# A change to a kernel

A Trainium2 kernel in raw Bass. Each change is traced through the code before it is run; then its result is given, and at the end why.

## The inputs

From the reference program:

~~~python
D_MODEL = 1024
BATCH = 1
SEQ = 512
DEPTH = 1
CONV_CH = D_MODEL
CONV_WIDTH = 31
N_HEADS = 16
HEAD_DIM = 64
ATTN_DIM = N_HEADS * HEAD_DIM
DILATION_GROUPS = ((128, 1), (512, 4), (2048, 16))
ATTN_BLOCK = 128
D_FF = 2816
FFN_CONV_WIDTH = 3
EPS = 1e-6
SPLITS = (2 * CONV_CH, 2 * CONV_CH + ATTN_DIM, 2 * CONV_CH + 2 * ATTN_DIM, 2 * CONV_CH + 3 * ATTN_DIM)
IN_COLS = 2 * CONV_CH + 3 * ATTN_DIM + 2 * D_MODEL
DEPTH_2 = 2
CHUNK = 64
Q_BLOCK = 128
N_MIXERS = 3
HEAD_DIM_2 = D_MODEL // N_HEADS
INNER = N_HEADS * HEAD_DIM_2
IDX_HEADS = 8
IDX_DIM = 64
TOPK_MAX = 256
DIFF_HEADS = N_HEADS // 2
DIFF_DIM = HEAD_DIM_2
ROPE_THETA = 10000.0
LN_EPS = 1e-5
RMS_EPS = 1e-5
ALPHA = (2.0 * DEPTH_2) ** 0.25
BETA = (8.0 * DEPTH_2) ** -0.25
A_IN = 4 * INNER + IDX_HEADS * IDX_DIM + IDX_HEADS + IDX_DIM
B_IN = 4 * INNER
C_IN = 4 * INNER
_drawn_inputs = setup_inputs
def setup_inputs(seed=0):
    out = dict(first_inputs(seed))
    for name, value in second_inputs(seed + 1).items():
        if name != "x":
            out[name + "_2"] = value
    return out
def setup_inputs(seed=0):
    import zlib
    import numpy as np
    out = dict(_drawn_inputs(seed))
    spreads = {}
    factors = {'gate_b': 8.0, 'conv_b': 3.847, 'q_norm_g': 3.914, 'k_norm_g': 3.407, 'ffn_conv_b': 3.867}
    for name, (base, spread) in spreads.items():
        noise = np.random.default_rng([zlib.crc32(name.encode()), seed]).standard_normal(out[name].shape)
        drawn = base * np.exp(spread * noise) if base else spread * noise
        out[name] = __import__('jax').numpy.asarray(drawn.astype(out[name].dtype))
    for name, factor in factors.items():
        out[name] = (out[name] * factor).astype(out[name].dtype)
    return out
~~~

## The kernel

This version passes the check below. Parts that the changes do not touch are left out, as marked.

~~~python
from contextlib import ExitStack
import math
import numpy as np
import concourse.bass as bass
from concourse import mybir
ALU = mybir.AluOpType
ACT = mybir.ActivationFunctionType
F32 = mybir.dt.float32
F32R = mybir.dt.float32r
I32 = mybir.dt.int32
P = 128
S = 512
D = 1024
KT = D // P
NT = S // P
# ... lines 16 to 91 left out
        return key[0], AFTER_SCORES[-1:]
    if key[0] in FIRST_HALVED and key[1] >= FIRST_HALVED[key[0]]:
        return key[0], AFTER_SCORES + AFTER_WEIGHTS
    return ("out_a", AFTER_SCORES + AFTER_WEIGHTS) if key[0] == "vb" else (None, ())
def slot_plan(plan):
    users = {s: -1 for s in range(3 + EXTRA)}
    slots, before = [], []
    for c, key in enumerate(plan):
        s = min((0, 1, 2) + more_slots(key)[1], key=lambda s: (users[s], s))
        slots.append(s)
        before.append(users[s] if users[s] >= 0 else None)
        users[s] = c
    return slots, before
def chunk_width(key):
    if key[0] == "down":
        a, b = GROUPS[key[1]]
        return (b - a) * P
    return CHUNK
LAG = 0.15
def through(tokens):
    return max([at for _, _, at in tokens], default=0.0)
class Engine:
    def __init__(self, sem):
        self.sem = sem
        self.count = 0
        self.time = 0.0
        self.reached = {}
        self.queue = []
    def wait(self, tokens):
        for sem, value, at in tokens:
            self.time = max(self.time, at)
            if self.reached.get(sem.name, 0) < value:
                self.reached[sem.name] = value
                self.queue.append(lambda e, s=sem, v=value: e.wait_ge(s, v))
    def run(self, fn, after=(), cost=0.1):
        self.wait(after)
        self.count += 1
        self.time += cost
        self.queue.append(lambda e: fn(e).then_inc(self.sem, 1))
        return (self.sem, self.count, self.time + LAG)
    def silent(self, fn, after=(), cost=0.0):
        self.wait(after)
        self.time += cost
        self.queue.append(fn)
    def play(self, e):
        for item in self.queue:
# ... lines 138 to 143 stand in the diff
        self.free = []
        self.open = False
        self.pending = False
    def release(self, tokens):
        self.free = tokens
        self.pending = False
class Block:
    def __init__(self, nc, ctx, io):
        self.nc = nc
        self.io = io
        base = nc.sbuf_base + 31 & ~31
        self.arena = ctx.enter_context(nc.sbuf_tensor("arena", [P, 212832 // 4], F32))
        K = 1024
        def at(name, kib, shape, dt=F32):
            return nc.alloc_sbuf_tensor_at(name, [P] + shape, dt, offset=base + int(kib * K))
        self.w_raw = [at(f"w_raw{i}", 4 * i, [CHUNK]) for i in range(3)]
        self.w_hi = [at(f"w_hi{i}", 12 + 4 * i, [CHUNK], F32R) for i in range(3)]
        self.w_lo = [at(f"w_lo{i}", 24 + 4 * i, [CHUNK], F32R) for i in range(3)]
        for i, a in enumerate((140, 148, 156, 164, 36)):
            self.w_hi.append(at(f"w_hi{3 + i}", a, [CHUNK], F32R))
            self.w_lo.append(at(f"w_lo{3 + i}", a + 4, [CHUNK], F32R))
        self.x_hi = at("x_hi", 44, [KT, S], F32R)
        self.x_lo = at("x_lo", 60, [KT, S], F32R)
        self.r0 = at("r0", 76, [KT, S])
        self.r0v = at("r0v", 76, [PAIRS, NT, P])
        self.r1 = at("r1", 92, [KT, S])
        self.r1v = at("r1v", 92, [PAIRS, NT, P])
        self.gates = at("gates", 108, [2 * KT, S])
        self.hid_hi = [at("hid0_hi", 108, [KT, S], F32R), self.x_hi]
        self.hid_lo = [at("hid0_lo", 124, [KT, S], F32R), self.x_lo]
        self.o_hi = at("o_hi", 108, [KT, S], F32R)
        self.o_lo = at("o_lo", 124, [KT, S], F32R)
        self.qi_both = [[at(f"qi_both{c}{a}", 108 + 4 * c + 2 * a, [S], F32R) for a in range(2)] for c in range(4)]
        self.ki_both = at("ki_both", 124, [S], F32R)
        self.ki_lo = at("ki_lo", 126, [S], F32R)
        self.score = at("score", 128, [1152])
        self.turned = [at(f"turned{s}", 136 + 2 * s, [S]) for s in range(2)]
        self.idle = [at(f"idle{s}", a, [S]) for s, a in enumerate((156, 158, 160, 162, 164, 133))]
        self.pad_lo = at("pad_lo", 156, [4, S + PAD])
        self.pad_hi = at("pad_hi", 140 - 8.5, [4, S + PAD])
        self.a_hi = at("a_hi", 140, [KT, S], F32R)
        self.a_lo = at("a_lo", 156, [KT, S], F32R)
        self.q_both = [[at(f"q_both{s}{a}", 140 + 8 * s + 2 * a, [S], F32R) for a in range(2)] for s in range(2)]
        self.k_both = [[at(f"k_both{s}{a}", 144 + 8 * s + 2 * a, [S], F32R) for a in range(2)] for s in range(2)]
        self.k_lo_first = [[at(f"k_lo_first{s}{a}", kib, [S], F32R) for a, kib in enumerate(pair)]
                           for s, pair in enumerate(((36, 38), (186, 194)))]
# ... lines 190 to 199 left out
        self.v_hl = at("v_hl", 176, [NT, 2, P], F32R)
        self.raw = [at(f"raw{s}", 180 + 2 * s, [S]) for s in range(2)]
        self.tok_raw = [at(f"tok_raw{j}", a, [NT, 2 * P]) for j, a in enumerate((180, 40))]
        self.soft = at("soft", 180, [1280])
        self.ident_r = at("ident_r", 185, [P], F32R)
        self.never_r = at("never_r", 185.5, [P], F32R)
        self.never = at("never", 186, [P])
        self.half = [at(f"half{s}", 184 + 2 * s, [S]) for s in range(2)]
        self.cos = at("cos", 184, [S])
        self.sin = at("sin", 186, [S])
        self.alibi = [at(f"alibi{s}", 188 + 2 * s, [S]) for s in range(2)]
        self.stick = at("stick", 188, [1280])
        self.select = at("select", 188, [1280])
        self.tmp = [at(f"tmp{s}", 192 + 2 * s, [S]) for s in range(2)]
        self.shift = [at(f"shift{k}", 188 + k, [HALF]) for k in range(KT)]
        self.vec = at("vec", 196, [NVEC])
        self.ident = at("ident", 198, [P])
        self.tri = at("tri", 198.5, [P], F32R)
        self.full = at("full", 199, [P], F32R)
        self.small = at("small", 199.5, [384])
        self.ext = [at(f"ext{s}", 201 + 2 * s, [S]) for s in range(3)]
        assert 207 * K <= 212832
        self.n_small = 0
        self.rope_set = [(self.raw[j], self.turned[j], self.ext[1 + j]) for j in range(2)] + [self.idle[0:3], self.idle[3:6]]
        psum = [Bank(ctx.enter_context(nc.psum_tensor(f"bank{i}", [P, S], F32))) for i in range(8)]
        self.psum = psum
        self.ring = psum[0:7]
        self.sbank = psum[3:5]
        self.tbank = psum[5:7]
        self.obank = psum[7]
        self.n_ring = 0
        def sem(name):
            return ctx.enter_context(nc.semaphore(name))
        self.pe = Engine(sem("pe_done"))
        self.act = Engine(sem("act_done"))
        self.dve = Engine(sem("dve_done"))
        self.pool = Engine(sem("pool_done"))
        self.sp = Engine(sem("sp_unused"))
        self.sem = sem
        self.dma_sems = {}
        self.plan = chunk_plan()
        self.phase_done = {}
        self.slots, self.slot_before = slot_plan(self.plan)
        self.n_dma = self.n_split = self.n_used = 0
        self.chunk_in = {}
        self.chunk_hi = {}
        self.chunk_lo = {}
# ... lines 247 to 252 stand in the diff
        self.due = []
        self.n_due = 0
        self.n_streams = 0
        self.beside = None
    def load(self, slot, out, in_, after=()):
        if slot not in self.dma_sems:
            self.dma_sems[slot] = [self.sem("dma_" + slot), 0]
        entry = self.dma_sems[slot]
        entry[1] += 16
        self.sp.silent(lambda e: e.dma_start(out, in_).then_inc(entry[0], 16), after, 0.1)
        self.dma_time = max(self.dma_time, self.sp.time) + max(0.5, out.shape[0] * size(out) * 4 / 340e3)
        return (entry[0], entry[1], self.dma_time + 2.0)
# ... lines 265 to 271 stand in the diff
            return e.transpose(out, in_, ident)
# ... lines 273 to 293 stand in the diff
        ready = through(after)
        by_act = max(self.act.time, ready) + size(out) * 0.00086
# ... lines 296 to 302 stand in the diff
        by_pool = max(self.pool.time, ready) + size(out) * 0.00225
        return (self.v_tt if by_dve < by_pool else self.p_tt)(out, a, b, op, after)
    def load_tables(self, which):
        self.act.silent(lambda e: e.add_instruction(mybir.InstLoadActFuncSet(
            act_func_set_id=which, name=self.nc.get_next_instruction_name(), engine=e.engine)))
    def cols(self, n):
        a = self.n_small
        self.n_small += n
        assert self.n_small <= 384
        return self.small[:, a:a + n]
    def v(self, name, j=0, n=1):
        a, w = VEC[name]
        assert j + n <= w
        return self.vec[:, a + j:a + j + n]
    def bank(self):
        while True:
            banks = [b for b in self.ring if not b.open and not b.pending]
            if banks:
                b = min(banks, key=lambda b: through(b.free))
                self.pe.wait(b.free)
                return b
            self.pop()
    def bank_soon(self):
        while all(b.open or b.pending or through(b.free) > self.pe.time for b in self.ring):
            yield 0.2
        b = self.bank()
        b.pending = True
        return b
    def acquire(self, b):
        self.need(lambda: not b.pending)
        self.pe.wait(b.free)
    def start(self, steps, time=None):
        self.resume(self.pe.time if time is None else time, steps)
    def resume(self, time, steps):
        self.now = time
        wait = next(steps, None)
        if wait is not None:
            self.n_due += 1
            due = time + wait if isinstance(wait, (int, float)) else max(time, through(wait))
            self.due.append((due, self.n_due, steps))
    def pop(self):
        first = min(self.due, key=lambda d: d[0:2])
        self.due.remove(first)
        assert first[0] < self.pe.time + 200
        self.resume(first[0], first[2])
    def pace(self):
        while self.due and min(d[0] for d in self.due) <= self.pe.time:
# ... lines 350 to 356 left out
    def know(self, table, key):
        while key not in table:
            yield 0.3
        return table[key]
# ... lines 361 to 363 left out
    def tick(self):
        self.pace()
        while self.beside is not None and self.dve.time < self.pe.time + 0.5:
# ... lines 367 to 381 left out
    def loads(self):
        while self.n_dma < len(self.plan):
            c = self.n_dma
            if c >= 3:
                yield [(yield from self.know(self.chunk_hi, c - 3))] + (yield from self.know(self.chunk_lo, c - 3))
# ... lines 387 to 392 left out
        after = [self.chunk_hi[c - 3]] + self.chunk_lo[c - 3] if c >= 3 else []
        self.chunk_in[c] = self.load(f"w{s}", self.w_raw[s][:, 0:w], self.io["weights"][c, :, 0:w], after)
        self.n_dma += 1
    def splits(self):
        while self.n_split < len(self.plan):
            c = self.n_split
            after = [(yield from self.know(self.chunk_in, c))]
            if self.slots[c] >= 3:
                scores, weights = yield from self.know(self.phase_done, more_slots(self.plan[c])[0])
                after += yield from self.know(scores if self.slots[c] in AFTER_SCORES else weights, HEADS - 1)
            if self.slot_before[c] is not None:
                after.append((yield from self.know(self.chunk_done, self.slot_before[c])))
# ... lines 405 to 408 left out
    def split(self, c, after):
# ... lines 410 to 414 left out
        for n in range(2):
            part = slice(w // 2 * n, w // 2 * (n + 1))
            behind = self.pool.time > self.now + 1.0 and self.dve.time < self.now + 0.3
# ... lines 418 to 454 left out
    def two_tiles(self, keys, hi, lo, ready, evict, n_k=KT, known=None, late=(), may=None, used=None):
        cs, bs = [], []
        def begin(key):
# ... lines 458 to 460 left out
        for key in keys:
            begin(key)
# ... lines 463 to 471 left out
        for key in late:
# ... lines 473 to 477 left out
            begin(key)
# ... lines 479 to 513 left out
    def move_values(self, src, out, t, scale, after):
        if t % 2 and scale is None:
            return self.v_copy(out, src, after)
        if t % 2:
            return self.v_ts(out, src, scale[:, t:t + 1], None, ALU.mult, after=after)
        if scale is None:
            return self.a_op(out, src, ACT.Copy, after)
        return self.a_op(out, src, ACT.Identity, after, scale=scale[:, t:t + 1])
    def values(self, name, ready, v_all, out_ready, scale, own=()):
        for half in range(2):
            moved, banks = [], []
            for c4 in range(4):
                c = self.take((name, 4 * half + c4))
                for j in range(2):
                    k = 2 * c4 + j
                    for t in range(NT):
# ... lines 530 to 535 left out
                        end = j == 1 and t == NT - 1
# ... lines 537 to 539 left out
                        if k == KT - 1:
# ... lines 541 to 546 left out
                            if t == NT - 1:
# ... lines 548 to 560 left out
    def half_values(self, name, x_ready, v_all):
# ... lines 562 to 564 left out
        for n, order in enumerate(orders):
            banks = {}
            for k, half, t in order:
# ... lines 568 to 574 left out
                end = k % 2 == 1 and t == NT - 1
# ... lines 576 to 578 left out
                if k == KT - 1:
# ... lines 580 to 582 left out
                    free = [tok for p in range(4) for tok in self.got(x_ready, (4 * half + p, n))]
                    done = self.move_values(src, v_all[:, 4 * half:4 * half + 4, t, :], t, None, [tok] + free)
                    b.release([done])
                    moved[half].append(done)
                    if t == NT - 1:
# ... lines 588 to 590 left out
    def column_sums(self, b, col, acc, start, last, after, tiles=range(NT)):
# ... lines 592 to 596 left out
    def rsqrt(self, m, y, t, ready):
        tok = self.v_ts(y.bitcast(I32), m.bitcast(I32), -0.5, MAGIC, ALU.mult, ALU.add, [ready])
        for _ in range(3):
            tok = self.v_tt(t, y, y, ALU.mult, [tok])
            tok = self.v_stt(t, t, -0.5, m, ALU.mult, ALU.mult, [tok])
            tok = self.v_stt(y, t, 1.5, y, ALU.add, ALU.mult, [tok])
        return tok
    def spread(self, b, y, after, tiles=range(NT)):
# ... lines 605 to 609 left out
    def rms(self, acc, ready, eps, y):
        yield ready
        b = yield from self.bank_soon()
        tok = self.column_sums(b, 0, acc, True, True, ready)
        yield [tok]
        m, t = self.stat_m, self.stat_t
        tok = self.v_ts(m, b.ap[:, 0:NT], 1.0 / D, eps, ALU.mult, ALU.add, [tok])
        b.release([tok])
        tok = self.rsqrt(m, y, t, tok)
# ... lines 619 to 621 left out
    def parts(self, hi, lo, src, ready, after=(), scale=None):
# ... lines 623 to 633 left out
    def stacked(self, tiles, src, ready, scale=1.0, low=None, slot=0):
# ... lines 635 to 649 left out
    def stacked_pair(self, p, j, src, ready, scale=1.0):
# ... lines 651 to 657 left out
    def zero_rows(self, tiles, after):
        self.k_lo = tiles
        self.zeros_ready = []
        for pair in tiles:
            for a in range(2):
                out = pair[a][:, :].bitcast(F32)
                self.zeros_ready.append(self.pool.run(lambda e, out=out: e.memset(out, 0.0), after, 0.3))
    def constants(self):
# ... lines 666 to 671 left out
        self.pair_m, self.pair_y, self.pair_t = self.cols(16), self.cols(16), self.cols(16)
        self.row_min = [self.cols(NT) for _ in range(2)]
        self.row_sum = [self.cols(NT) for _ in range(2)]
        self.row_inv = [self.cols(NT) for _ in range(2)]
        self.top8 = [self.cols(8) for _ in range(NT)]
        self.wi = self.cols(NT * IDX_HEADS)
# ... lines 678 to 682 left out
    def scaled_constants(self):
        w = self.v("conv_w", 0, KT * TAPS)
        self.conv_w_ready = self.v_ts(w, w, 0.5, None, ALU.mult, after=[self.vec_in])
        self.gate_b_ready = self.v_ts(self.half_gate_b, self.v("gate_b", 0, 2 * KT), 0.5, None, ALU.mult, after=[self.vec_in])
        self.q_g_ready = self.v_ts(self.neg_q_g, self.v("q_norm_g"), -0.125, None, ALU.mult, after=[self.vec_in])
    def load_x(self, j, after=()):
        return self.load(f"x{j}", self.r1[:, 2 * j:2 * j + 2, :], self.io["x"][:, 2 * j:2 * j + 2, :], after)
    def first_norm(self):
# ... lines 691 to 746 left out
        def squares():
            sums[0] = self.a_op(acc[:, :], self.r1[:, 0, :], ACT.Square, [x_in[0]])
            for k in range(1, KT):
                sq = self.tmp[k % 2][:, :]
                after = [x_in[k], (yield from self.know(sums, max(k - 2, 0)))]
# ... lines 752 to 758 left out
        def add(k, sq, t):
            yield [t]
            before = yield from self.know(sums, k - 1)
# ... lines 762 to 765 left out
        def norm():
            tok = yield from self.know(sums, KT - 1)
# ... lines 768 to 782 left out
    def glu_evict(self, key, b, tok):
# ... lines 784 to 788 left out
        wide = yield from self.know(self.wide_ready, "h")
        th = self.tmp[c % 2][:, :]
        free = (yield from self.know(self.glu_done, c - 2)) if c >= 2 else wide
        yield [tok] + free + wide
        t = self.v_tt(th, b.ap[:, :], self.wide_inv[:, :], ALU.mult, [tok] + free + wide)
# ... lines 794 to 801 left out
    def conv(self):
# ... lines 803 to 805 left out
        for c in range(KT):
            while c not in self.glu_done or through(self.glu_done[c]) > max(self.pe.time, self.dve.time) + 0.5:
# ... lines 808 to 811 left out
            for w in range(TAPS):
# ... lines 813 to 815 left out
                if w == 0:
                    last[0] = self.v_ts(out, src, tap, self.v("conv_b", c), ALU.mult, ALU.add,
                                        self.glu_done[c] + [self.conv_w_ready] + self.pads_ready)
                elif w == 1:
                    last[1] = self.v_ts(out, src, tap, None, ALU.mult, after=odd_free)
# ... lines 821 to 826 left out
            self.start(self.conv_square(c, even, sq_acc[:, :], done), self.pe.time)
# ... lines 828 to 845 left out
    def gate_evict(self, key, b, tok):
# ... lines 847 to 849 left out
        self.gate_slot[g] = slot
        out = self.gates[:, slot, :]
        after = [tok] + (yield from self.know(self.wide_ready, "h"))
        for j in range(4):
            if 131.5 + (j + 1) * 2.1172 > 108 + 2 * slot and 131.5 + j * 2.1172 < 110 + 2 * slot:
                after += yield from self.pad_known(4 + j)
        yield after
        t = self.v_tt(out, b.ap[:, :], self.wide_inv[:, :], ALU.mult, after)
        b.release([t])
        yield [t]
        self.gate_ready[g] = self.a_op(out, out, ACT.Tanh, [t, self.gate_b_ready], scale=0.5, bias=self.half_gate_b[:, g:g + 1])
    def head_columns(self, kind, pp):
        while pp and 2 * pp - 1 not in self.qk_ready:
            yield "idle"
        banks = []
        for half in range(2):
            c = self.take((kind, pp, half))
            wh, wl = self.w_hi[self.slots[c]], self.w_lo[self.slots[c]]
            for n in range(2):
                if half == 0:
                    banks.append(self.bank())
                    banks[n].open = True
                b = banks[n]
                for i in range(4):
                    k = 4 * half + i
                    cols = slice(2 * P * i, 2 * P * (i + 1))
                    for j in range(2):
                        last = k == KT - 1
                        signal = last and j == 1 or n == 1 and i == 3 and j == 1
                        toks = slice((2 * n + j) * P, (2 * n + j + 1) * P)
                        out = b.ap[:, 2 * P * j:2 * P * (j + 1)]
                        x_hi, x_lo = self.x_hi[:, k, toks], self.x_lo[:, k, toks]
                        again = j == 1
                        self.mm(out, x_hi, wh[:, cols], k == 0 and j == 0, False, self.h_ready[k] + [self.got(self.chunk_hi, c)],
                                resumed=again)
                        self.mm(out, x_lo, wh[:, cols], False, False, resumed=again)
                        tok = self.mm(out, x_hi, wl[:, cols], False, last, self.got(self.chunk_lo, c), signal=signal,
                                      resumed=again)
                    if k == KT - 1:
                        b.open = False
                        b.pending = True
                        self.start(self.head_rows(kind, pp, n, b, tok))
                    if n == 1 and i == 3:
                        self.chunk_done[c] = tok
                    self.tick()
                    yield
    def head_rows(self, kind, pp, n, b, tok):
# ... lines 897 to 922 stand in the diff
            part = raw[:, S * i:S * (i + 1)].rearrange("p (h d) -> p h d", d=64)
            scale = y[:, 8 * i:8 * i + 8].rearrange("p (h o) -> p h o", o=1).to_broadcast([P, 8, 64])
            done.append(self.tt(part, part, scale, ALU.mult, [tok, t1] + self.first_rows))
        self.norm_done = done
        toks = []
        for a in range(2):
            toks += yield from self.turn_rows(2 * pp + a, j, a, done)
        self.turned_rows[j] = toks
    def turn_rows(self, p, j, a, ready):
        yield ready + (yield from self.slot_free(p))
        b = yield from self.bank_soon()
        for t in range(NT):
            tok = self.turn(b.ap[:, t * P:(t + 1) * P], self.tok_raw[j][:, t, a * P:(a + 1) * P], self.ident[:, :], ready,
                            signal=t == NT - 1)
        self.start(self.turned_pair(p, j, b, tok), self.now)
        return [tok]
    def turned_pair(self, p, j, b, tok):
        g = self.neg_q_g if j == 0 else self.v("k_norm_g")
        toks = yield from self.stacked_pair(p, j, b.ap, [tok, self.q_g_ready], g)
        b.release(toks)
        self.half_ready[(p, j)] = toks
        if (p, 1 - j) in self.half_ready:
            self.qk_ready[p] = self.half_ready[(p, 0)] + self.half_ready[(p, 1)]
    def slot_free(self, p):
        return (yield from self.know(self.s_done, 2 * p - 3)) if p >= 2 else []
    OFF = (0, 128, 384, 768)
    KOFF = (0, 512, 1024, 896)
    def score_tile(self, h, i, b, off, start, signal):
        p = h // 2
        q, k, k_lo = self.q_both[p % 2][h % 2], self.k_both[p % 2][h % 2], self.k_lo[p % 2][h % 2]
        n = P * (i + 1)
        rows = slice(i * P, (i + 1) * P)
        out = b.ap[:, off:off + n]
        self.mm(out, q[:, rows], k[:, 0:n], start, False)
        return self.mm(out, q[:, rows], k_lo[:, 0:n], False, True, signal=signal)
    def soft_min(self, h, i, b, off, tok):
        s = h % 2
        n = P * (i + 1)
        pr = self.prob[s][:, self.OFF[i]:self.OFF[i] + n]
        bias, ready = self.bias(h, i)
        src = b.ap[:, off:off + n]
        low = self.row_min[s][:, i:i + 1]
        def fn(e):
            return e.tensor_tensor_reduce(pr, src, bias, 1.0, 3e38, ALU.add, ALU.min, low)
        return self.dve.run(fn, [tok] + ready + self.t_done.get(h - 2, []), 0.07 + n * 0.00106)
    def soft_exp(self, h, i, tok):
# ... lines 969 to 972 left out
    def scores_a(self, h):
# ... lines 974 to 978 left out
        t3 = self.soft_min(h, 3, b0, 0, k3)
        b0.release([t3])
# ... lines 981 to 984 left out
        t2 = self.soft_min(h, 2, b1, 0, k2)
# ... lines 986 to 988 left out
        def steps():
            for i, t in ((3, t3), (2, t2), (0, t0)):
# ... lines 991 to 993 left out
    def scores_b(self, h):
# ... lines 995 to 1002 left out
        def steps():
            yield [t1]
            yield from self.know(self.exps[h], 0)
# ... lines 1006 to 1009 left out
            inv = self.dve.run(lambda e: e.reciprocal(self.row_inv[s], self.row_sum[s]), exps)
# ... lines 1011 to 1017 left out
    def turn_keys(self, h, j, b, off, signal):
        ready = self.got(self.p_ready, h)
        for i in range(j, NT):
            src = self.prob[h % 2][:, self.OFF[i] + j * P:self.OFF[i] + (j + 1) * P]
            n = off + (i - j) * P
            tok = self.turn(b.ap[:, n:n + P], src, self.ident[:, :], [ready[i]], signal=signal and i == NT - 1)
# ... lines 1024 to 1026 left out
        after = [tok] + self.pv_done.get(h - 1, [])
# ... lines 1028 to 1032 left out
        t2 = self.v_tt(lo, b.ap[:, 0:n], hi.bitcast(F32), ALU.subtract, after + [t])
# ... lines 1034 to 1054 left out
    def split_v(self, p, v_all):
        after = (yield from self.know(self.v_ready, p)) + self.pv_done.get(2 * p - 1, [])
# ... lines 1057 to 1063 left out
        for hi, lo, src, t in his:
# ... lines 1065 to 1103 left out
    def ripe(self, tokens, banks):
        if tokens is None or any(b.pending for b in banks):
            return math.inf
        return max([through(tokens)] + [through(b.free) for b in banks])
    def weave(self, streams, total=None, reserve=0, slack=0, ahead=None):
# ... lines 1109 to 1111 left out
        while waiting:
# ... lines 1113 to 1117 left out
            if times[n] > self.pe.time:
# ... lines 1119 to 1138 left out
    def heads(self, v_all, *amounts):
        b0, b1 = self.sbank
        t0, t1 = self.tbank
        def weights(h):
            if all((h, j) in self.pt_ready for j in range(NT)) and h // 2 in self.v_split:
                return [t for j in range(NT) for t in self.pt_ready[(h, j)]] + self.v_split[h // 2]
# ... lines 1145 to 1153 left out
                self.weigh(h, self.pt_hi, self.pt_lo, lambda j: self.got(self.pt_ready, (h, j)), self.obank)
                self.n_heads += 1
        def scoring():
            for h in range(HEADS):
                yield lambda: (self.may_score(h), [b0, b1])
                self.before_scores(h)
                self.scores_a(h)
                yield lambda: ([], [b0])
                self.scores_b(h)
        self.in_heads = True
        self.weave([weighing(), scoring()], *amounts)
        self.in_heads = False
    def may_score(self, h):
        bias = [self.bias(h, i)[1] for i in range(NT)]
        if h // 2 in self.qk_ready and None not in bias and (h < 2 or h - 2 in self.t_done):
            return [t for ts in bias for t in ts] + self.qk_ready[h // 2]
    def fetch_alibi(self, h):
        if h < HEADS and h not in self.alibi_in:
            s = h % 2
            self.alibi_in[h] = self.load(f"alibi{s}", self.alibi[s][:, :], self.io["alibi"][h], self.bias_used.get(h - 2, []))
    def first_mixers(self):
        self.glu_done, self.pad_free, self.conv_done = {}, {}, {}
        self.gate_slot, self.gate_ready, self.n_gates = {}, {}, 0
        self.v_ready = {}
        self.reset_heads("attn_out")
        self.alibi_in = {}
        self.half_o = [self.half[0], self.half[0]]
        self.need(lambda: self.full_ready is not None)
        self.half_free = {a: [self.tri_ready, self.full_ready] for a in range(2)}
        self.fetch_alibi(0)
        self.fetch_alibi(1)
        self.h_used = {}
        def ready(k):
            return self.h_ready[k]
        self.beside = self.conv()
        glu = [(n, c) for c in range(KT) for n in ("aval", "agate")]
        for _ in self.two_tiles(glu[0:2], self.h, self.hl, ready, self.glu_evict):
            pass
        for _ in self.tiles(glu[2:], self.h, self.hl, ready, self.glu_evict):
            pass
        self.ring = self.psum
        for _ in self.values("v", ready, self.r1v, lambda: self.h_ready[KT - 1] + self.wide_ready["h"], self.h_inv):
            pass
        def pads():
            toks = []
            for c in range(4):
# ... lines 1200 to 1206 stand in the diff
            for key in gate_order()[:-2]:
                if key[0] == "gate":
                    yield from self.tiles([key], self.h, self.hl, ready, self.gate_evict)
                elif key[2] == 0:
                    yield from self.head_columns(*key[0:2])
            yield from self.two_tiles(gate_order()[-2:], self.h, self.hl, ready, self.gate_evict, used=self.h_used)
            yield from self.two_tiles([("attn_out", 0), ("attn_out", 1)], self.h, self.hl, lambda k: self.got(self.os_ready, k),
                                      self.attn_evict, KT, self.os_ready, [("attn_out", 2)], lambda: True)
        self.ring = self.psum[0:3]
        self.dense = work()
        self.in_heads = True
        self.n_filled = 0
        self.pt_free = pads
        self.bias = lambda h, i: (self.alibi[h % 2][:, 384 - P * i:S], [self.alibi_in[h]] if h in self.alibi_in else None)
        self.before_scores = lambda h: self.fetch_alibi(h + 1)
        self.o_out = lambda p: (self.r1[:, p, :], self.v_split[p])
        self.finish = self.first_o
        self.heads(self.r1v, 32 * KT + 24, 0, 8)
        self.fill(1000)
    def first_o(self, p):
        h_used = yield from self.know(self.h_used, p)
        self.os_ready[p] = yield from self.parts(self.x_hi[:, p, :], self.x_lo[:, p, :], self.r1[:, p, :], self.o_ready[p],
                                                 h_used)
    def attn_evict(self, key, b, tok):
        g = KT + key[1]
        after = [tok, (yield from self.know(self.gate_ready, g))]
        yield after
        gt = self.gates[:, self.gate_slot[g], :]
        t = self.v_stt(gt, gt, 1.0, b.ap[:, :], ALU.add, ALU.mult, after)
        b.release([t])
        self.y_b[key[1]] = t
    def first_out(self):
        x_in = [self.load_x(j, self.got(self.os_ready, 2 * j) + self.got(self.os_ready, 2 * j + 1)) for j in range(4)]
        a_ready = {}
        def conv_norm():
            for c in range(KT):
                yield from self.pad_known(c)
            bank, bt, _ = yield from self.rms(self.ext[2][:, :], [self.conv_sq], 1e-6, self.stat_y)
            yield [bt]
            for k in range(KT):
                t = self.v_stt(self.r0[:, k, :], self.r0[:, k, :], self.v("conv_norm_g", k), bank.ap[:, :], ALU.mult, ALU.mult,
                               [bt, self.conv_done[k]])
                if k == KT - 1:
                    bank.release([t])
                self.start(conv_silu(k, t), self.now)
                yield 1.45
        def conv_silu(k, t):
            r = self.r0[:, k, :]
            th = self.ext[k % 2][:, :]
            after = [t] + ((yield from self.know(th_free, k - 2)) if k >= 2 else [])
# ... lines 1257 to 1269 left out
        def conv_evict(key, b, tok):
# ... lines 1271 to 1274 left out
            t = self.v_stt(gb, gb, 2.0, ga, ALU.mult, ALU.add, [t, (yield from self.know(self.y_b, c))])
# ... lines 1276 to 1290 left out
        def square(c, x, t):
# ... lines 1292 to 1294 left out
            else:
                before = yield from self.know(self.sq_tok, c - 1)
# ... lines 1297 to 1305 left out
    def feed_forward(self):
        wide = self.ext[0][:, :]
        def norm():
            tok = yield from self.know(self.sq_tok, KT - 1)
# ... lines 1310 to 1317 left out
        def up_evict(key, b, tok):
# ... lines 1319 to 1323 left out
            after = [tok] + (yield from self.know(self.wide_ready, "h2"))
            if i >= 2:
                after += yield from self.know(buf_free, i - 2)
# ... lines 1327 to 1337 left out
            val = yield from self.know(z_used, i)
# ... lines 1339 to 1382 left out
    def rope(self, j, b, tok, scale, rows):
        raw, sh, out = self.rope_set[j]
        free = self.rope_free.get(j, [])
        r = slice(0, rows)
        t = self.a_op(raw[r, :], b.ap[r, :], ACT.Copy, [tok] + free, scale=scale)
        yield [t]
        for q in range(rows // 32):
            a, o = 32 * q, 32 * (q ^ 1)
            moved = self.load(f"turn{j}", sh[a:a + 32, :], raw[o:o + 32, :], [t] + free + self.hid_used)
        t1 = self.v_stt(out[r, :], b.ap[r, :], scale, self.cos[r, :], ALU.mult, ALU.mult, [tok, t, self.cos_in] + free)
        b.release([t1])
        yield [moved, self.sin_in]
        t2 = self.p_tt(sh[r, :], sh[r, :], self.sin[r, :], ALU.mult, [moved, self.sin_in])
        yield [t1, t2]
        return self.v_tt(out[r, :], out[r, :], sh[r, :], ALU.add, [t1, t2])
    def index_evict(self, key, b, tok):
        kind, c = key
        if kind == "qi":
            j = (1, 2, 3, 0)[c]
            if j == 0:
                yield from self.know(self.qi_ready, "ki")
# ... lines 1404 to 1413 left out
        src = self.rope_set[0][2][0:64, :]
        t1 = self.a_op(self.ki_both[0:64, :], src, ACT.Copy, [t] + self.hid_used)
        t2 = self.a_op(self.ki_both[64:128, :], src, ACT.Copy, [t] + self.hid_used)
        yield [t1]
        hi = self.ki_both[0:64, :].bitcast(F32)
        t3 = self.v_tt(self.ki_lo[0:64, :], src, hi, ALU.subtract, [t, t1] + self.hid_used)
        t4 = self.v_tt(self.ki_lo[64:128, :], src, hi, ALU.subtract, [t, t1])
        self.rope_free[0] = [t2, t4]
        self.qi_ready["ki"] = [t1, t2, t3, t4]
    def index_weights(self, wcol, tw):
        yield [tw]
        wb = yield from self.bank_soon()
        for q in range(NT):
            done = self.turn(wb.ap[:, 64 * q:64 * q + 64], wcol[64:128, q * P:(q + 1) * P], self.ident[64:128, 64:128], [tw],
                             signal=q == NT - 1)
        yield [done]
        for q in range(NT):
            self.wi_ready = self.v_ts(self.wi[:, IDX_HEADS * q:IDX_HEADS * (q + 1)], wb.ap[:, 64 * q:64 * q + IDX_HEADS],
# ... lines 1432 to 1434 left out
    def index_scores(self):
        t0 = self.v_fill(self.score[:, :], 0.0, self.hid_used)
        for i in range(1, NT):
            a = self.SOFF[i] + P * i
            t0 = self.v_fill(self.score[0:64, a + 64:a + P], -BIG, [t0])
        tok = {i: t0 for i in range(1, NT)}
# ... lines 1441 to 1443 left out
        def add(n, i, hd, b, t):
            w = P * (i + 1)
            rel = self.rel[n % 4][:, 0:w]
            free = (yield from self.know(rel_free, n - 4)) if n >= 4 else []
            t = self.a_op(rel, b.ap[:, 0:w], ACT.Relu, [t] + free, scale=0.125)
# ... lines 1449 to 1475 left out
    def choose(self):
        tok = dict(self.score_done)
        for _ in range(K_TOP // 8):
            for i in (3, 2, 1):
                src = self.score[:, self.SOFF[i]:self.SOFF[i] + P * (i + 1)]
                top = self.top8[i]
                tok[i] = self.dve.run(lambda e, top=top, src=src: e.max(top, src), [tok[i]], 0.07 + size(src) * 0.00104)
                yield
            for i in (3, 2, 1):
                src = self.score[:, self.SOFF[i]:self.SOFF[i] + P * (i + 1)]
                top = self.top8[i]
                tok[i] = self.dve.run(lambda e, top=top, src=src: e.match_replace(src, top, src, GONE), [tok[i]],
                                      0.07 + size(src) * 0.00104)
                yield
        for i in (1, 2, 3):
            src = self.score[:, self.SOFF[i]:self.SOFF[i] + P * (i + 1)]
            out = self.select[:, self.OFF[i]:self.OFF[i] + P * (i + 1)]
            self.select_ready[i] = [self.v_ts(out, src, -1e38, BIG, ALU.is_gt, ALU.mult, [tok[i]])]
# ... lines 1494 to 1496 left out
        after = [tok] + self.x_ready[p]
# ... lines 1498 to 1503 left out
    def gated(self, p):
        o = self.r0[:, p, :]
        after = self.o_ready[p] + [(yield from self.know(self.gate_ready, p))]
        yield after
        t = self.tt(o, o, self.r1[:, p, :], ALU.mult, after)
        after = [t for j in (0, 1) for t in self.rope_free.get(j, [])] if p >= 6 else []
        toks = yield from self.parts(self.o_hi[:, p, :], self.o_lo[:, p, :], o, [t], after)
        self.os_ready[p] = toks
    def sparse_mixer(self):
# ... lines 1513 to 1531 left out
        def evict(key, b, tok):
# ... lines 1533 to 1537 left out
            yield from (self.know(done, (p - 1, j)) if p else self.know(self.qi_ready, 0 if j else 3))
# ... lines 1539 to 1553 left out
        self.pt_free = lambda: self.know(self.rope_free, 3)
# ... lines 1555 to 1562 left out
    def mix_evict(self, key, b, t, halves=(0, 1)):
# ... lines 1564 to 1580 left out
        else:
            before = yield from self.know(u_sq, (c - 1, halves[0]))
# ... lines 1583 to 1599 left out
    def half_norm(self, half, u_ready, u_sum, u_sq, g, bias, finish, paces):
        end = (KT - 1, half)
        t_u = yield from self.know(u_sum, end)
        t_q = yield from self.know(u_sq, end)
# ... lines 1604 to 1609 left out
        t = self.column_sums(b, NT, self.ext[2], False, True, [t_q], tiles)
        yield [t]
        t1 = self.v_ts(mu, b.ap[:, 2 * half:2 * half + 2], 1.0 / D, None, ALU.mult, after=[t])
        t2 = self.v_ts(m, b.ap[:, NT + 2 * half:NT + 2 * half + 2], 1.0 / D, None, ALU.mult, after=[t])
# ... lines 1614 to 1616 left out
        t = self.v_ts(m, m, 0.0, 4e-5, ALU.max, ALU.add, [t])
        t = self.rsqrt(m, y, s, t)
# ... lines 1619 to 1642 left out
        t2 = self.v_stt(lo, u, bias, hi.bitcast(F32), ALU.add, ALU.subtract, [t1])
        self.x_ready[(k, half)] = [t1, t2]
    def result(self, k, half, g, bias, rates, shifts, tok):
# ... lines 1646 to 1648 left out
        after = [tn] + ((yield from self.know(self.shift_used, k)) if half else [])
# ... lines 1650 to 1665 left out
    def z_tiles(self, h):
# ... lines 1667 to 1672 left out
        for j in (1, 3, 2, 0):
# ... lines 1674 to 1679 left out
            if j == 3:
                out = banks[1].ap.rearrange("p (a c) -> p a c", a=NT)[:, ::3, :]
# ... lines 1682 to 1688 left out
    def softplus(self, h, zs):
        soft = self.soft
        free = (yield from self.know(self.sp_ready, h - 1)) if h else []
        self.soft_read = {}
        for n, (o, src, t) in enumerate(zs):
            yield [t] + free
            self.start(self.softplus_piece(h, n, o, src, t, free), self.now)
    def softplus_piece(self, h, n, o, src, t, free):
        so = self.soft[:, o:o + src.shape[1]]
        t1 = self.v_ts(so, src, 40.0, None, ALU.min, after=[t] + free)
        yield [t1]
        t2 = self.a_op(so, so, ACT.Exp, [t1])
        t2 = self.a_op(so, so, ACT.Ln, [t2], bias=1.0)
        yield [t2]
        t3 = self.v_tt(so, src, so, ALU.max, [t2])
        self.z_read[h] = self.z_read.get(h, []) + [t3]
        if n == 1:
            self.start(self.softplus_both(h, [t3] + self.soft_tail), self.now)
        self.soft_tail = [t3]
        after = [t3] + ((yield from self.know(self.sums_done, h - 1)) if h else [])
        hi, lo = self.sp_hi[:, o:o + src.shape[1]], self.sp_lo[:, o:o + src.shape[1]]
# ... lines 1710 to 1712 left out
        t2 = self.tt(lo, so, hi.bitcast(F32), ALU.subtract, after + [t])
# ... lines 1714 to 1718 left out
    def softplus_both(self, h, after):
        yield after
        t = self.tt(self.both[:, :], self.soft[:, 1152:1280], self.soft[:, 896:1024], ALU.add, after)
        toks = yield from self.parts(self.both_hi[:, :], self.both_lo[:, :], self.both[:, :], [t],
                                     [(yield from self.know(self.sums_done, h - 1))[0]] if h else [])
        self.sp_parts(h, 3, toks + [t])
    def stick_sums(self, h):
# ... lines 1726 to 1729 left out
        for j in (0, 1, 3, 2):
            for j2 in range(j, NT if j >= 2 else NT - 1):
# ... lines 1732 to 1736 left out
                last = j2 == NT - 1
# ... lines 1738 to 1746 left out
        def steps():
# ... lines 1748 to 1751 left out
            for o, w, src, tok, b, js in pieces:
                after = [tok] + ((yield from self.know(self.pv_done, h - 1)) if h else [])
                yield after
                self.start(piece(o, w, src, after, b, js, ready), self.now)
            yield from self.know(ready, 2)
            yield from self.know(ready, 1)
            self.a_ready[h] = ready
        def piece(o, w, src, after, b, js, ready):
# ... lines 1760 to 1764 left out
            t3 = self.tt(lo, st, hi.bitcast(F32), ALU.subtract, [t2] + after)
            for j in js:
                ready[j] = [t1, t3]
        self.start(steps())
    def stick_gate(self, p, b, tok):
        g, s = self.r1[:, p, :], self.ext[1 + p % 2][:, :]
        after = [tok] + self.x_ready[(p, 1)] + ([(yield from self.know(self.gate_ready, p - 2))] if p >= 2 else [])
        yield after
        t1 = self.v_ts(s, b.ap[:, :], -1.0, 40.0, ALU.mult, ALU.min, after)
        yield [t1]
        t2 = self.a_op(g, b.ap[:, :], ACT.Copy, after + [t1], scale=-1.0)
# ... lines 1776 to 1895 left out
def fixed_inputs():
    slopes = np.float32(2.0) ** (np.float32(-8.0) * np.arange(1, HEADS + 1, dtype=np.float32) / np.float32(HEADS))
# ... lines 1898 to 1907 left out
    inv = np.float32(1.0) / (np.float32(10000.0) ** (np.arange(0, 64, 2, dtype=np.float32) / np.float32(64)))
    ang = np.arange(S, dtype=np.float32)[:, None] * inv[None, :]
# ... lines 1910 to 1975 left out
def kernel(**inputs):
# ... lines 1977 to 1989 left out
    io = {name: nc.dram_tensor("in_" + name, a.shape, F32, kind="ExternalInput").ap() for name, a in arrays.items()}
# ... lines 1991 to 1995 left out
~~~

## The check

Each version is built for the chip and then run in the instruction-level simulator with its race detector on. The run must end, and the outputs must be finite and agree with the reference within bounds. A version can fail by a data race, a semaphore race, a deadlock, NaN or inf, wrong values, a read of memory that it has not written, or a refusal by the build. The simulator fills memory that was never written with NaN and refuses most reads of bytes that still belong to an earlier tile. The race detector takes semaphore waits and drains, with what follows from them, as order. Queue order serves between TensorE's matmuls and transposes, except in the row-tile case below; on another engine it does not order a compute instruction's write after an earlier compute instruction's read, whatever the distance. It also counts as data races, when nothing orders them, two engines on one PSUM bank and 32-partition quadrant, reads included; two matmuls from different row tiles of one tiling mode into one bank and quadrant; and two Pool instructions in which different Q7 cores both read or both write the same 16 partitions, the cores being counted from each operand's start partition. A wait on an engine's compute instruction covers its earlier compute instructions. Most reads of SBUF or PSUM bytes last written under another tensor's name are refused, padding included.

## Change 1, to the kernel above

~~~diff
--- before.py
+++ after.py
@@ -138,6 +138,8 @@
             item(e)
 def size(ap):
     return math.prod(ap.shape[1:])
+def banked(ap):
+    return type(ap.tensor).__name__.startswith("PSum")
 class Bank:
     def __init__(self, ap):
         self.ap = ap
@@ -247,6 +249,7 @@
         self.chunk_done = {}
         self.early = {}
         self.act_full = False
+        self.shared = 0.0
         self.dma_time = 0.0
         self.n_filled = 0
         self.now = 0.0
@@ -265,7 +268,7 @@
     def mm(self, out, lhsT, rhs, start, stop, after=(), signal=False, resumed=False):
         def fn(e):
             return e.matmul(out, lhsT, rhs, start=start, stop=stop, skip_group_check=resumed)
-        cost = max(out.shape[-1], P) / 2400 * (1 if lhsT.dtype == F32R else 4)
+        cost = max(0.06, size(out) * 0.000425 + 0.0105) if lhsT.dtype == F32R else 0.112
         return self.pe.run(fn, after, cost) if signal else self.pe.silent(fn, after, cost)
     def turn(self, out, in_, ident, after=(), signal=False):
         def fn(e):
@@ -273,21 +276,34 @@
         return self.pe.run(fn, after, 0.107) if signal else self.pe.silent(fn, after, 0.107)
     def a_op(self, out, in_, func, after=(), **kw):
         return self.act.run(lambda e: e.activation(out, in_, func, **kw), after, 0.07 + size(out) * 0.00086 + 0.09 * len(kw))
+    def meet(self, engine, after, cost):
+        begin = max(engine.time, through(after))
+        if begin < self.shared < begin + 2.0:
+            cost += self.shared - begin
+        self.shared = begin + cost
+        return cost
     def v_copy(self, out, in_, after=()):
         return self.dve.run(lambda e: e.tensor_copy(out, in_), after, 0.07 + size(out) * 0.0008)
     def v_tt(self, out, a, b, op, after=()):
-        return self.dve.run(lambda e: e.tensor_tensor(out, a, b, op), after, 0.07 + size(out) * 0.00106)
+        cost = 0.07 + size(out) * 0.00106
+        if not (banked(a) or banked(b)):
+            cost = self.meet(self.dve, after, cost)
+        return self.dve.run(lambda e: e.tensor_tensor(out, a, b, op), after, cost)
     def v_ts(self, out, a, s1, s2, op0, op1=None, after=()):
         cost = 0.07 + size(out) * 0.0008
         if op1 is None:
             return self.dve.run(lambda e: e.tensor_scalar(out, a, s1, None, op0), after, cost)
         return self.dve.run(lambda e: e.tensor_scalar(out, a, s1, s2, op0, op1), after, cost)
     def v_stt(self, out, a, s, b, op0, op1, after=()):
-        return self.dve.run(lambda e: e.scalar_tensor_tensor(out, a, s, b, op0, op1), after, 0.07 + size(out) * 0.00115)
+        cost = 0.07 + size(out) * 0.00115
+        if not (banked(a) or banked(b)):
+            cost = self.meet(self.dve, after, cost)
+        return self.dve.run(lambda e: e.scalar_tensor_tensor(out, a, s, b, op0, op1), after, cost)
     def v_fill(self, out, value, after=()):
         return self.dve.run(lambda e: e.memset(out, value), after, 0.07 + size(out) * 0.0006)
     def p_tt(self, out, a, b, op, after=()):
-        return self.pool.run(lambda e: e.tensor_tensor(out, a, b, op), after, 0.06 + size(out) * 0.00225)
+        cost = self.meet(self.pool, after, 0.06 + size(out) * 0.00233)
+        return self.pool.run(lambda e: e.tensor_tensor(out, a, b, op), after, cost)
     def p_copy(self, out, in_, after=()):
         return self.p_ts(out, in_, 1.0, 0.0, ALU.mult, ALU.add, after)
     def copy(self, out, in_, after=()):
@@ -296,7 +312,8 @@
         by_pool = max(self.pool.time, ready) + size(out) * 0.0012
         return self.a_op(out, in_, ACT.Copy, after) if by_act < by_pool else self.p_copy(out, in_, after)
     def p_ts(self, out, a, s1, s2, op0, op1, after=()):
-        return self.pool.run(lambda e: e.tensor_scalar(out, a, s1, s2, op0, op1), after, 0.06 + size(out) * 0.0012)
+        cost = self.meet(self.pool, after, 0.25 + size(out) * 0.0008)
+        return self.pool.run(lambda e: e.tensor_scalar(out, a, s1, s2, op0, op1), after, cost)
     def tt(self, out, a, b, op, after=()):
         ready = through(after)
         by_dve = max(self.dve.time, ready) + size(out) * 0.00106
@@ -897,26 +914,28 @@
         j = 0 if kind == "q" else 1
         raw = self.tok_raw[j].rearrange("p t c -> p (t c)")
         rows = raw[:, S * n:S * (n + 1)]
-        free = self.turned_rows[j] + self.square_free
+        m = self.n_squares
+        self.n_squares += 1
+        free = (yield from self.know(self.squares_done, m - 1)) + self.turned_rows[j]
         t1 = self.a_op(rows, b.ap[:, :], ACT.Copy, [tok] + free)
         sq = self.tmp[0][:, :]
         t2 = self.a_op(sq, b.ap[:, :], ACT.Square, [tok] + free)
         b.release([t2])
         yield [t2]
-        m, y, w = self.pair_m, self.pair_y, self.pair_t
+        mean, y, w = self.pair_m, self.pair_y, self.pair_t
         src = sq.rearrange("p (h d) -> p h d", d=64)
-        t3 = self.dve.run(lambda e: e.tensor_reduce(m[:, 8 * n:8 * n + 8], src, mybir.AxisListType.X, ALU.add), [t2] + self.norm_done,
+        t3 = self.dve.run(lambda e: e.tensor_reduce(mean[:, 8 * n:8 * n + 8], src, mybir.AxisListType.X, ALU.add), [t2] + self.norm_done,
                           0.07 + S * 0.00106)
-        self.square_free = [t3]
+        self.squares_done[m] = [t3]
         if n == 0:
             self.first_rows = [t1, t3]
             return
         inv2 = self.h_inv2.rearrange("p (t o) -> p t o", o=1).to_broadcast([P, NT, 4])
         inv = self.h_inv.rearrange("p (t o) -> p t o", o=1).to_broadcast([P, NT, 4])
-        m3, y3 = m.rearrange("p (t h) -> p t h", t=NT), y.rearrange("p (t h) -> p t h", t=NT)
+        m3, y3 = mean.rearrange("p (t h) -> p t h", t=NT), y.rearrange("p (t h) -> p t h", t=NT)
         tok = self.v_stt(m3, m3, 1.0 / 64, inv2, ALU.mult, ALU.mult, self.first_rows + [t3] + self.wide_ready["h"])
-        tok = self.v_ts(m, m, 1e-6, None, ALU.add, after=[tok])
-        tok = self.rsqrt(m, y, w, tok)
+        tok = self.v_ts(mean, mean, 1e-6, None, ALU.add, after=[tok])
+        tok = self.rsqrt(mean, y, w, tok)
         tok = self.v_tt(y3, y3, inv, ALU.mult, [tok])
         done = []
         for i in range(2):
@@ -1200,7 +1219,7 @@
                 toks += yield from self.pad_known(c)
             return toks
         self.turned_rows = {j: self.glu_done[KT - 2] + self.glu_done[KT - 1] for j in range(2)}
-        self.square_free = []
+        self.n_squares, self.squares_done = 0, {-1: []}
         self.zero_rows(self.k_lo_first, self.glu_done[KT - 1])
         self.norm_done = []
         def work():
~~~

### Trace

1. The diff, hunk by hunk.
- `banked`: a Python helper that tests the operand's tensor class name. No instruction.
- `self.shared = 0.0`: a model clock.
- `mm`: new cost only.
- `meet`, `v_tt`, `v_stt`, `p_tt`, `p_ts`: new costs. They move `dve.time`, `pool.time` and token times, which steer `tt`, `copy`, `bank`, `pace`, `pop` and the build-time order of all generators.
- `head_rows`: `square_free` becomes the table `squares_done`, indexed by `n_squares`, read through `know`; `m` is renamed `mean`. Touches `tmp[0]` (192 to 194 KiB), `tok_raw[j]`, `pair_m`, `pair_y`, `pair_t`, bank `b`, `act_done`, `dve_done`.
- `first_mixers`: `self.n_squares, self.squares_done = 0, {-1: []}`.

2. `banked` and `meet`. No new operand, tensor or instruction is emitted, so space and operand rules are untouched. `banked` reads `ap.tensor`, which every access pattern holds; a false answer only adds cost. `meet` adds less than 2.0 per call, by `begin < self.shared < begin + 2.0`. `after` is always a list of 3-tuples, as `through` needs. The assert `first[0] < self.pe.time + 200` is far from such increments one at a time; their sum cannot be formed by hand.

3. Costs. `mm` with 512 columns in F32R: 0.2133 before, 512 × 0.000425 + 0.0105 = 0.228 after. With 256 columns, as in `head_columns`: 0.107 before, 0.119 after. A non-F32R matmul of up to 128 columns: 0.213 before, 0.112 after. VectorE and Pool clocks run later. Waits come from tokens, not times, so a new order is safe wherever a token is fetched with `know`, `got` or a `pending` flag. It is unsafe where an attribute is read that a later generator step has yet to update.

4. Semaphores. `run` increments an engine's own semaphore by 1 and counts in queue order; `wait` only names tokens of instructions already queued. A wait therefore always points backwards in build order, and no cycle can form on the device. In `rope`, four loads share `turn{j}` and the wait is on the last `moved`, the full count. That is unchanged by timing, given `free` in their `after`.

5. The square buffer, by hand. Calls arrive as n=0 then n=1 of each `(kind, pp)`. Call m=0: `know` finds key -1, `free` is `turned_rows[j]`, the `glu_done` tokens that release `tmp[0]`. It emits t1, t2, then `yield [t2]`. Call m=1 starts later: at `k == KT - 1` of n=1, four trips of 6 matmuls, about 2.9 model units. If `squares_done[0]` is absent, `know` yields 0.3 and retries. Square m=1 thus waits on reduce 0 before it overwrites `tmp[0]`. A middle call and the last call behave alike: key m-1 is set by `self.squares_done[m] = [t3]` before the `return` for n=0. The old attribute could be stale under the slower clocks; the table closes that gap.

6. Does the new yield leave the bank exposed? `head_columns` sets `b.pending = True` before `self.start(...)`, and only `b.release([t2])` clears it. `bank()` skips pending banks and calls `pop()`, which resumes the polling generator. Both readers t1 and t2 are on ScalarE, and a wait on t2 covers t1. No second engine meets the bank.

7. Can the poll starve? Call m waits for call m-1, which is either polling for m-2 or due at t2's time in `self.due`. The chain ends at key -1. `pop` takes the smallest due time, and polling raises its own by 0.3 each time, so call m-1 is reached.

8. `first_rows`. It is set right after `squares_done[m]` in the same step of n=0. Call n=1 passes `know` only after that step, so it reads its own pair's tokens. The next group's n=0 passes `know` only after this n=1 has set its key, and `first_rows` is read in that same step with no yield between. No overwrite comes early.

9. `norm_done` and `pair_m`. After `squares_done[m] = [t3]`, n=1 runs without a yield through the `v_stt`, `rsqrt`, both `tt` and `self.norm_done = done`. The next reduce into `mean` is emitted later and waits on `done`, which follows the whole token chain. The next `rsqrt` write of `y` follows that reduce, so it follows the readers of `y` on VectorE or Pool. The rename is complete: `m` is used only as index, and `mean` appears in the reduce, `m3`, `v_ts` and `rsqrt`. The lambda binds locals of its own generator.

10. `turned_rows[j]`: can it be stale? Python evaluates the `yield from` first, then reads the attribute, so the read is no earlier than before. It is set only after both `turn_rows` have emitted their transposes of `tok_raw[j]`. The next writer of the same j is group pp+1, and `head_columns` holds it: `while pp and 2 * pp - 1 not in self.qk_ready`. For pp=1 that is `qk_ready[1]`, set when both kinds of pair 1 have finished `turned_pair`. That generator is started inside `turn_rows` for a=1, just before `return [tok]`; the assignment follows in the same Python step, long before `self.start(self.head_rows(...))` after eight k trips. The stored list holds the signalled transposes of both a, so the Copy t1 waits on them.

11. `square_free` elsewhere. The diff removes the three printed uses. The left-out lines are not visible, and the diff does not touch them.

12. Other order-dependent attributes. `soft_min` uses `t_done.get(h - 2, [])`, guarded by `h - 2 in self.t_done` in `may_score`. `fetch_alibi(h + 1)` uses `bias_used.get(h - 1, [])`; it is called from `scoring` after `scores_b(h - 1)`, but the line that sets `bias_used` is left out. `split_v` reads `pv_done.get(2 * p - 1, [])` and `rope` reads `rope_free.get(j, [])`; part of their guards is left out, though a `know(done, (p - 1, j))` is printed ahead of the rope eviction. `soft_tail` is read by piece n=1 and set by piece 0; pieces start in order and each yields on its own VectorE then ScalarE tokens, whose model times rise in queue order, so piece 0 stays ahead.

13. Engine switches in `tt` and `copy`. A printed call such as the `done` multiply has SBUF operands on partitions 0 to 127, legal on both engines, and takes order from `[tok, t1] + self.first_rows`. The Trainium skill, page "GPSIMD Engine Reference", warns that consecutive Pool instructions do not order the Q7 cores; with full 128-partition operands each core keeps its own 16 partitions. Operands of `stacked` and `parts` are left out.

14. Weighing. No certain fault appears in the printed lines. The possible one is a race from a reordered build at a `.get` guard whose setter is left out. The riskiest changed access is the Square write into `tmp[0]` against the previous reduce, closed by `know(self.squares_done, m - 1)`. The version is expected to pass.

Verdict before the run: it passes the check (chance of passing: 70 in 100).

### Result

The version passed the check. It also gave the right result on a Trainium2 chip.

## Why change 1 passed

A near version failed with a data race:

~~~text
RaceCondition: Single-core race (core 0)
WRITE(tmp0_146) without proper synchronization with prior op READ(tmp0_146) which is DVE instruction #622, but this WRITE is only synchronized with DVE instructions through #616.
Prior Instruction I-14391 : DVE TensorReduce wait:S[pool_done]>=164 out=[dt.float32@small_160_set+46:[[384, 128], [1, 8]]] in=[dt.float32@tmp0_146_set:[[512, 128], [64, 8], [1, 64]]] op=AluOpType.add axis=AxisListType.X  update:S[dve_done]++1
Current Instruction I-11034 : ACT Activation out=[dt.float32@tmp0_146_set:[[512, 128], [1, 512]]] in=[dt.float32@bank0_set:[[512, 128], [1, 512]], 0, 1, 0] func=ActivationFunctionType.Square  update:S[act_done]++1
~~~

From that version to this one (the hunks that bear on the fault; one other is left out):

~~~diff
--- before.py
+++ after.py
@@ -915,5 +915,7 @@
         raw = self.tok_raw[j].rearrange("p t c -> p (t c)")
         rows = raw[:, S * n:S * (n + 1)]
-        free = self.turned_rows[j] + self.square_free
+        m = self.n_squares
+        self.n_squares += 1
+        free = (yield from self.know(self.squares_done, m - 1)) + self.turned_rows[j]
         t1 = self.a_op(rows, b.ap[:, :], ACT.Copy, [tok] + free)
         sq = self.tmp[0][:, :]
@@ -921,9 +923,9 @@
         b.release([t2])
         yield [t2]
-        m, y, w = self.pair_m, self.pair_y, self.pair_t
+        mean, y, w = self.pair_m, self.pair_y, self.pair_t
         src = sq.rearrange("p (h d) -> p h d", d=64)
-        t3 = self.dve.run(lambda e: e.tensor_reduce(m[:, 8 * n:8 * n + 8], src, mybir.AxisListType.X, ALU.add), [t2] + self.norm_done,
+        t3 = self.dve.run(lambda e: e.tensor_reduce(mean[:, 8 * n:8 * n + 8], src, mybir.AxisListType.X, ALU.add), [t2] + self.norm_done,
                           0.07 + S * 0.00106)
-        self.square_free = [t3]
+        self.squares_done[m] = [t3]
         if n == 0:
             self.first_rows = [t1, t3]
@@ -1218,5 +1220,5 @@
             return toks
         self.turned_rows = {j: self.glu_done[KT - 2] + self.glu_done[KT - 1] for j in range(2)}
-        self.square_free = []
+        self.n_squares, self.squares_done = 0, {-1: []}
         self.zero_rows(self.k_lo_first, self.glu_done[KT - 1])
         self.norm_done = []
~~~

The weak place is `tmp[0]` in `head_rows`: ScalarE's Square writes it and VectorE's `tensor_reduce` reads it, on every call. Between two engines the check takes only semaphore waits and drains, with what follows from them, as order. The Trainium skill, "Trainium Architecture — The Big Picture", agrees that engines synchronize only through semaphores.

The near version took its wait from `self.square_free`, which is read when a call starts but set only after `yield [t2]`. A call that starts before the previous call resumes picks up an older reduce's token, or the empty list that the attribute began with. The message shows the result: the Square into `tmp0` is ordered behind DVE #616, and the reduce that reads it is #622. The message does not name the calls; likely the n=0 reduce and the n=1 Square of one group.

The same lines stand in the original kernel. No line guards them there; likely only build order did, the old costs resuming the earlier call first. The new costs leave 24 matmuls × 0.119, about 2.9 model units, between the n=0 and n=1 starts, where the old left 24 × 0.107, about 2.6; so this gap did not shrink, and the printed lines do not show which clock moved the order.

This version reads `know(self.squares_done, m - 1)`, which yields until `self.squares_done[m] = [t3]` of the previous call has run. Square m then waits on reduce m-1 at any costs. `{-1: []}` starts the chain, and `b.pending` holds the bank during the poll.

The trace in hindsight. Step 5 decided it, naming the stale attribute and the `know` that closes it; steps 6 to 9 cover the new yield.

Step 3's "VectorE and Pool clocks run later" does not hold for every call: a `p_ts` of 512 columns that meets no other costs 0.25 + 512 × 0.0008, about 0.66, where it cost 0.674 before.

Step 10's "after eight k trips" counts the trips of n=0 alone. The first `head_rows` starts on the twelfth trip: four each for n=0 and n=1 in half 0, four for n=0 in half 1. The conclusion stands.

Step 4's "four loads" is a guess: the count is `rows // 32`, and the callers are left out. Steps 11, 12 and 13 rested on left-out lines. The pass settles those doubts, and step 2's assert, for this build order; other costs are not run.

To carry over. When a change alters the costs that order a kernel's build-time generators, check each wait token held in an attribute that is set after a `yield` and read by another call. A token fetched by index, blocking until it exists, does not depend on that order.
